# A change to a kernel

A Trainium2 kernel in raw Bass. Each change is traced through the code before it is run; then its result is given, and at the end why.

## The inputs

From the reference program:

~~~python
D_MODEL = 1024
BATCH = 1
SEQ = 1024
DEPTH = 1
DEC_BATCH = 8
DEC_SEQ = 4
PAST_LEN = 8192
PAGE_SIZE = 128
H_A = 4
DV_A = D_MODEL // H_A
DK_A = DV_A // 2
QK_A = H_A * DK_A
CONV_W = 4
H_B = 4
DV_B = D_MODEL // H_B
DK_B = DV_B // 2
QK_B = H_B * DK_B
GLA_RANK = 16
GLA_TAU = 16.0
CHUNK = 64
D_FF = ((8 * D_MODEL // 3 + 255) // 256) * 256
EPS = 1e-6
SPLIT_SIZES = (2 * QK_A, H_A * DV_A, H_A * DV_A, H_A, H_A,
               QK_B, QK_B, H_B * DV_B, H_B * DV_B, GLA_RANK,
               D_MODEL, D_MODEL)
N_IN = 2 * QK_A + 2 * H_A * DV_A + 2 * H_A + 2 * QK_B + 2 * H_B * DV_B + GLA_RANK + 2 * D_MODEL
kernel_name = "hybrid_mlstm_gla_adaln_step"
_drawn_inputs = setup_inputs
def setup_inputs(seed: int = 0) -> dict:
    key = jax.random.key(seed)
    ks = jax.random.split(key, 32)
    nrm = jax.random.normal
    D = D_MODEL
    inp = {}
    inp["x_prompt"] = nrm(ks[0], (BATCH, SEQ, D), jnp.float32)
    inp["x_sample"] = nrm(ks[1], (DEC_BATCH, DEC_SEQ, D), jnp.float32)
    inp["state_conv"] = nrm(ks[2], (DEPTH, DEC_BATCH, CONV_W - 1, 2 * QK_A), jnp.float32)
    inp["state_C"] = 0.1 * nrm(ks[3], (DEPTH, DEC_BATCH, H_A, DK_A, DV_A), jnp.float32)
    inp["state_n"] = nrm(ks[4], (DEPTH, DEC_BATCH, H_A, DK_A), jnp.float32)
    inp["state_m"] = 0.5 * nrm(ks[5], (DEPTH, DEC_BATCH, H_A), jnp.float32)
    inp["state_S"] = (DK_B ** -0.5) * nrm(ks[6], (DEPTH, DEC_BATCH, H_B, DK_B, DV_B), jnp.float32)
    inp["c_prompt"] = nrm(ks[7], (BATCH, D), jnp.float32)
    inp["c_sample"] = nrm(ks[8], (DEC_BATCH, D), jnp.float32)
    inp["g_norm1"] = 1.0 + 0.05 * nrm(ks[9], (DEPTH, D), jnp.float32)
    inp["g_norm2"] = 1.0 + 0.05 * nrm(ks[10], (DEPTH, D), jnp.float32)
    inp["w_ada"] = 0.5 * D ** -0.5 * nrm(ks[11], (DEPTH, D, 6 * D), jnp.float32)
    inp["b_ada"] = 0.02 * nrm(ks[12], (DEPTH, 6 * D), jnp.float32)
    inp["w_in"] = D ** -0.5 * nrm(ks[13], (DEPTH, D, N_IN), jnp.float32)
    inp["conv_w"] = 0.5 * nrm(ks[14], (DEPTH, CONV_W, 2 * QK_A), jnp.float32)
    inp["conv_b"] = 0.02 * nrm(ks[15], (DEPTH, 2 * QK_A), jnp.float32)
    inp["b_igate"] = 0.1 * nrm(ks[16], (DEPTH, H_A), jnp.float32)
    inp["b_fgate"] = jnp.linspace(3.0, 6.0, H_A, dtype=jnp.float32)[None, :] + 0.1 * nrm(ks[17], (DEPTH, H_A), jnp.float32)
    inp["g_head_a"] = 1.0 + 0.05 * nrm(ks[18], (DEPTH, H_A, DV_A), jnp.float32)
    inp["w_alpha"] = GLA_RANK ** -0.5 * nrm(ks[19], (DEPTH, GLA_RANK, QK_B), jnp.float32)
    inp["b_alpha"] = 2.0 + 0.1 * nrm(ks[20], (DEPTH, QK_B), jnp.float32)
    inp["g_head_b"] = 1.0 + 0.05 * nrm(ks[21], (DEPTH, H_B, DV_B), jnp.float32)
    inp["w_out"] = D ** -0.5 * nrm(ks[22], (DEPTH, D, D), jnp.float32)
    inp["w_ffn_gate"] = D ** -0.5 * nrm(ks[23], (DEPTH, D, D_FF), jnp.float32)
    inp["w_ffn_up"] = D ** -0.5 * nrm(ks[24], (DEPTH, D, D_FF), jnp.float32)
    inp["w_ffn_down"] = D_FF ** -0.5 * nrm(ks[25], (DEPTH, D_FF, D), jnp.float32)
    inp["g_final"] = 1.0 + 0.05 * nrm(ks[26], (D,), jnp.float32)
    return inp
def setup_inputs(seed=0):
    import zlib
    import numpy as np
    out = dict(_drawn_inputs(seed))
    spreads = {}
    factors = {'g_head_a': 7.318, 'g_head_b': 5.242, 'g_norm2': 3.851}
    for name, (base, spread) in spreads.items():
        noise = np.random.default_rng([zlib.crc32(name.encode()), seed]).standard_normal(out[name].shape)
        drawn = base * np.exp(spread * noise) if base else spread * noise
        out[name] = __import__('jax').numpy.asarray(drawn.astype(out[name].dtype))
    for name, factor in factors.items():
        out[name] = (out[name] * factor).astype(out[name].dtype)
    return out
~~~

## The kernel

This version passes the check below. Parts that the changes do not touch are left out, as marked.

~~~python
from contextlib import ExitStack
import concourse.bass as bass
from concourse import mybir
F32 = mybir.dt.float32
F32R = mybir.dt.float32r
BF16 = mybir.dt.bfloat16
U8 = mybir.dt.uint8
ALU = mybir.AluOpType
ACT = mybir.ActivationFunctionType
P = 128
D = 1024
KC = D // P
SEQ = 1024
NSEQ, SLEN = 8, 4
NS = NSEQ * SLEN
T = SEQ + NS
NC = SEQ // P
NT = NC + 1
H, DK, DV = 4, 128, 256
VX = DV + 1
W4 = 4
RANK = 16
FF = 2816
FT = FF // P
EPS = 1e-6
QSCALE = DK ** -0.5
TAU = 16.0
BIG = 1e30
NPC = 3
PC = T // NPC
NCOND = 1 + NSEQ
ZP = SEQ + W4 - 1
ZS = SLEN + W4 - 1
ZN = ZP + NSEQ * ZS
ZO = ZN - (W4 - 1)
KEEP = (W4 - 1) * NCOND
QK = H * DK
C_QA, C_KA = 0, QK
C_VA = 2 * QK
C_OA = C_VA + H * DV
C_IF = C_OA + H * DV
C_QB = C_IF + 2 * H
C_KB = C_QB + QK
C_VB = C_KB + QK
C_RB = C_VB + H * DV
C_LR = C_RB + H * DV
C_GA = C_LR + RANK
C_GB = C_GA + D
V_BADA = 0
V_G1 = V_BADA + 6 * KC
V_G2 = V_G1 + KC
V_CW = V_G2 + KC
V_CB = V_CW + W4 * KC
V_HA = V_CB + KC
V_HB = V_HA + KC
V_AL = V_HB + KC
NV = V_AL + H
LEVELS = [64, 32, 16, 8, 4, 2, 1]
NL = len(LEVELS) + 1
ROW_A, ROW_W, ROW_L = 0, 32, 64
def wait(e, sem, v):
    if not (isinstance(v, int) and v <= 0):
        e.wait_ge(sem, v)
class Steps:
    def __init__(self, engine, sem, per=0):
        self.e, self.sem, self.per, self.base, self.n, self.i = engine, sem, per, None, 0, 0
    def turn(self, i):
        if self.per:
            if self.base is None:
                self.base = self.n
            self.i, self.n = i, 0
    def value(self):
        return self.i * self.per + ((self.base or 0) + self.n)
    def did(self, ins):
        ins.then_inc(self.sem, 1)
        self.n += 1
        return self.n
    def link(self, ins):
        self.did(ins)
        self.e.wait_ge(self.sem, self.value())
def bc(ap, n):
    return ap.to_broadcast(list(ap.shape[:-1]) + [n])
def mid(ap, n):
    return ap.unsqueeze(1).to_broadcast([ap.shape[0], n, ap.shape[1]])
def setup_phase(nc, g, a):
    with ExitStack() as ctx:
        sb = lambda n, s, d=F32: ctx.enter_context(nc.sbuf_tensor(n, s, d))
        sem = lambda n: ctx.enter_context(nc.semaphore(n))
        NX = 4
        xs = sb("x_rows", [P, NX, D])
        X = sb("x_turned_rows", [P, KC, T])
# ... lines 92 to 95 left out
        NW, KH, NA = 3, 2, 4
# ... lines 97 to 104 left out
        NTMP = 4
# ... lines 106 to 118 left out
        SMALLB, ADAB = g.ps[4], g.ps[5]
        O_V, O_C, O_N, O_S = 0, P, P + KC * NCOND, P + KC * NCOND + NSEQ * H
        def turned(t, b):
            n = P if t < NC else NS
            return g.ps[(2 * t + b) % 4][:, :].rearrange("p (k t) -> p k t", t=P)[:, :, 0:n]
        JO = (0, 2, 1, 3)
        PARTS = [(0, 512), (512, 512), (SEQ, NS)]
        with nc.Block() as block:
            @block.sync
            def _(sp):
                def small(dst, src):
                    sp.dma_start(dst, src).then_inc(s_small, 16)
                small(vr[V_BADA:V_G1, :], a["b_ada"].rearrange("o (r c) -> (o r) c", c=P))
                small(vr[V_G1:V_G2, :], a["g_norm1"].rearrange("o (r c) -> (o r) c", c=P))
# ... lines 133 to 171 left out
                def keep(v, base, pattern, chan, fill=0.0, op=ge):
                    st.link(pool.affine_select(out=v, in_=v, compare_op=op, fill=fill, base=base,
                                               pattern=pattern, channel_multiplier=chan))
# ... lines 175 to 233 left out
                def ada_columns(j):
                    pe.wait_ge(s_arow, JO.index(j) + 1)
                    for n in range(4 * j, 4 * j + 4):
                        last = pe.transpose(ADAB[:, n * NCOND:(n + 1) * NCOND], ar[:, n * P:(n + 1) * P], g.ident[0:NCOND, 0:NCOND])
                    return last
# ... lines 239 to 299 left out
                def row(n):
                    dve.wait_ge(s_adau, KH * (n + 1))
                    dve.tensor_copy(ar[:, JO[n] * 512:(JO[n] + 1) * 512], g.ps[6 + n % 2][0:NCOND, :]).then_inc(s_arow, 1)
                def normed(k):
                    if k >= NTMP:
                        dve.wait_ge(s_lov if k % 2 else s_lo, (k - NTMP) // 2 + 1)
                    for b, (c0, m) in enumerate(PARTS):
                        ins = dve.tensor_tensor(tmp[:, k % NTMP, c0:c0 + m], X[:, k, c0:c0 + m], g.ps[b][:, 0:m], ALU.mult)
                    ins.then_inc(s_xn, 1)
                def affine(c):
                    dve.wait_ge(s_ada, c + 1)
                    four = slice(4 * c, 4 * c + 4)
                    for base in (0, KC):
                        n0 = base + 4 * c
                        st.did(dve.tensor_tensor(g.ada[:, n0:n0 + 4, :], ADAB[:, n0 * NCOND:(n0 + 4) * NCOND].rearrange("p (n c) -> p n c", c=NCOND),
                                                 bc(g.vec[:, n0:n0 + 4].unsqueeze(2), NCOND), ALU.add))
                    dve.wait_ge(s_dve, st.value())
                    st.link(dve.scalar_tensor_tensor(am[:, four, :], g.ada[:, KC + 4 * c:KC + 4 * c + 4, :], 1.0,
                                                     bc(g.vec[:, V_G1 + 4 * c:V_G1 + 4 * c + 4].unsqueeze(2), NCOND), ALU.add, ALU.mult))
                def lower(k):
                    dve.wait_ge(s_hi, k + 1)
                    dve.tensor_tensor(g.Hl[:, k, :], tmp[:, k % NTMP, :], g.Hh[:, k, :].bitcast(F32), ALU.subtract).then_inc(s_lov, 1)
                def shifted(k):
                    dve.wait_ge(s_xn, k + 1)
                    h = tmp[:, k % NTMP, :]
                    v = h[:, SEQ:T].rearrange("p (b r) -> p b r", r=SLEN)
                    st.did(dve.tensor_tensor(v, v, bc(am[:, k, 1:NCOND].unsqueeze(2), SLEN), ALU.mult))
                    st.did(dve.tensor_scalar(h[:, 0:SEQ], h[:, 0:SEQ], am[:, k, 0:1], g.ada[:, k, 0:1], ALU.mult, ALU.add))
                    dve.wait_ge(s_dve, st.value())
                    dve.tensor_tensor(v, v, bc(g.ada[:, k, 1:NCOND].unsqueeze(2), SLEN), ALU.add).then_inc(s_ht, 1)
# ... lines 330 to 354 left out
TILES = {"S": ["small", "q", "v0", "k", "v1"],
# ... lines 356 to 358 left out
NS_TILES, NW_TILES = len(TILES["S"]), len(TILES["A"])
COLUMN = {("A", "q"): (C_QB, DK), ("A", "k"): (C_KB, DK), ("A", "v"): (C_VB, DV), ("A", "o"): (C_OA, DV), ("A", "g"): (C_GA, DV),
          ("B", "q"): (C_QA, DK), ("B", "k"): (C_KA, DK), ("B", "v"): (C_VA, DV), ("B", "o"): (C_RB, DV), ("B", "g"): (C_GB, DV)}
CHAIN = [f"chunk{c}" for c in range(NC)]
SAMPLE = [f"sample{b}" for b in range(NSEQ)]
AT_SLOT = {
# ... lines 365 to 388 left out
USES = {"decay": 3, "scores": 3, "interq": 3, "keys": 3, "vt0": 3, "vt1": 3, "sample_out": 1, "turn0": 3, "turn1": 3,
        "alpha": 3, "rows_t": 3, **{s: 2 for s in CHAIN}, **{s: 1 for s in SAMPLE}, **{f"ada{q}": 1 for q in range(4)},
        **{f"level{l}": 1 + (l >= NL - 3) + (l == NL - 1) for l in range(NL)}}
def timeline(w):
    out, stages = [], sorted(AT_SLOT[w], key=lambda x: x[1])
    for s in range(6 * len(TILES[w])):
        out.append(("piece", s // 6, s // 3 % 2, s % 3))
        out += [(n,) for n, at in stages if at == s]
    assert len([x for x in out if len(x) == 1]) == len(stages)
    return out
TIMELINE = {w: timeline(w) for w in TILES}
USE = {w: {} for w in TILES}
NUSE = {}
# ... lines 402 to 408 left out
BEGUN = 1
NRB = 4
def uses_before(w, i, n):
    b = n % NRB
    mine = lambda w, m: sum(1 for x in range(m) if x % NRB == b)
    total, own = NUSE["S"], mine("S", NUSE["S"])
    if w == "S":
        return n, mine("S", n)
    total, own = total + i * (NUSE["A"] + NUSE["B"]), own + i * (mine("A", NUSE["A"]) + mine("B", NUSE["B"]))
    if w in "BL":
        total, own = total + NUSE["A"], own + mine("A", NUSE["A"])
    return total + n, own + mine(w, n)
def tile_index(w, i, l):
    return l if w == "S" else i * 2 * NW_TILES + (NS_TILES + l + (NW_TILES if w in "BL" else 0))
def after(w, i, l, h, by):
    l, h = l + (h + by) // 2, (h + by) % 2
    while l >= len(TILES[w]):
        l -= len(TILES[w])
        if w == "L":
            return None
        if w == "B":
            w, i = "A", i + 1
        else:
            w, i = ("A" if w == "S" else "L" if isinstance(i, int) and i == H - 1 else "B"), i
    return w, i, l, h
def static(i, per, k, n):
    assert per % n == 0
    return k % n, i * (per // n) + k // n
NEARLY = 5
RAW = 4
def w_half(w_in, w, i, l, h):
    name = TILES[w][l]
    base, step = COLUMN["B" if w in "SL" else w, name[0]]
    head = 0 if w == "S" else i + 1 if w == "B" and name[0] in "qkv" else i
    return w_in[:, 4 * h:4 * h + 4, bass.ds(head * step + (base + (P if name[1:] == "1" else 0)), P)]
def mixer_phase(nc, g, a, loops=True):
    with ExitStack() as ctx:
        sb = lambda n, s, d=F32: ctx.enter_context(nc.sbuf_tensor(n, s, d))
        sem = lambda n: ctx.enter_context(nc.semaphore(n))
        SPL = 2
# ... lines 449 to 451 left out
        Q = [g.early[:, 0, 0:T], sb("q_b", [P, T])]
        K = [g.early[:, 1, 0:T], sb("k_b", [P, T])]
        V = [sb("v_a", [P, NT, VX]), sb("v_b", [P, NT, VX])]
        VS, Z, CV = g.early[:, 2, 0:T], g.early[:, 3, :], g.early[:, 4, :]
        G = sb("gate", [P, 2, T])
        TG = sb("gate_t", [P, T])
        AT = sb("scores_t", [P, T])
        QD = sb("q_decayed", [P, T])
        KD = sb("k_decayed", [P, NT * P])
        TA = sb("temp_a", [P, T])
        TB = sb("temp_b", [P, T])
        ST = sb("sample_state", [P, NSEQ, VX])
        SS = sb("state", [P, 2, VX])
        M = sb("mix", [P, 2, T])
        HS = sb("sample_heads", [P, VX])
        QM = sb("q_masked", [P, NSEQ, NS])
# ... lines 468 to 508 left out
        def half(w, i, l, h):
            per = 4 * NW_TILES
            if w == "S":
                k, j = 2 * l + h, 0
            else:
                k, j = 2 * (NS_TILES + l + (NW_TILES if isB(w) else 0)) + h, i
            r, turns = static(j, per, k, RAW)
            s, _ = static(j, per, k, SPL)
            return r, s, turns, j * per + k
        def piece(w, i, l, c):
            per = 3 * 2 * NW_TILES
            if w == "S":
                k, j = 3 * l + c, 0
            else:
                k, j = 3 * (NS_TILES + l + (NW_TILES if isB(w) else 0)) + c, i
            return static(j, per, k, 4)
        def two(w, i, per=1, first=0):
            return i * (2 * per) + (first + (per if isB(w) else 0))
        def span(c):
            return c * PC, PC
        def wait_piece(e, w, i, l, c):
            if c < 2:
                t = tile_index(w, i, l)
                e.wait_ge(s_piece, t * 2 + (c + 1))
            else:
                e.wait_ge(s_used, half(w, i, l, 1)[3] + 1)
        def wait_evacuated(e, w, i, l):
            b, turns = piece(w, i, l, NPC - 1)
            e.wait_ge(s_pfree[b], turns + 1)
        def wait_use(e, w, i, n):
            e.wait_ge(s_full, uses_before(w, i, n)[0] + 1)
        def apart(e):
            e.nop(nofuse=True)
        def wait_read_use(e, w, i, n):
            e.wait_ge(s_free[n % NRB], uses_before(w, i, n)[1] + 1)
        def wait_read(e, w, i, stage):
            wait_read_use(e, w, i, USE[w][stage] + USES[stage] - 1)
        RB = lambda n: g.ps[4 + n % NRB]
        free = lambda n: s_free[n % NRB]
        PARTS = [(0, 512), (512, 512), (SEQ, NS)]
        def chunks(v):
            return v[:, 0:SEQ].rearrange("p (c t) -> p c t", t=P)
        HP = P // 2
        def halves(v, l, right):
            hs = LEVELS[l]
            return v.rearrange("p (n w) -> p n w", w=2 * hs)[:, :, hs * right:hs * (1 + right)]
        def seqs(v):
            return v[:, SEQ:T].rearrange("p (b t) -> p b t", t=SLEN)
        def run(engine, turn, body):
            body("S", 0)
            if loops:
                with engine.Fori(0, H - 1) as i:
                    body("A", i)
                    body("B", i)
            else:
                for i in range(H - 1):
                    body("A", i)
                    body("B", i)
            body("A", H - 1)
            body("L", H - 1)
        with nc.Block() as block:
            @block.sync
            def _(sp):
                def load_half(w, i, l, h):
                    r, _, turns, before = half(w, i, l, h)
                    sp.wait_ge(s_lo, before - (RAW - 1))
                    sp.dma_start(raw[:, r], w_half(w_in, w, i, l, h)).then_inc(s_w[r], 16)
                small = [(bif[:, 0:1], a["b_igate"].rearrange("o h -> h o")), (bif[:, 1:2], a["b_fgate"].rearrange("o h -> h o")),
                         (m0[:, :], a["state_m"][0].rearrange("b h -> h b")), (wal[64:64 + RANK, :], a["w_alpha"][0])]
                sp.nop().then_inc(s_sts, BEGUN)
                sp.nop().then_inc(s_mst, BEGUN)
                for dst, src in small:
                    sp.dma_start(dst, src, allow_slow_non_contiguous=True).then_inc(s_small, 16)
                def window(w, i):
                    for x in TIMELINE[w]:
# ... lines 584 to 588 left out
                        elif x[0].startswith("ada_load"):
                            q = int(x[0][-1])
                            n = two(w, i, 4) + q
                            wait_use(sp, w, i, USE[w][f"ada{q - 1}"] if q else 0)
                            sp.dma_start(wad[:, :, :], w_ada[:, :, bass.ds(n * P + 2 * D, P)]).then_inc(s_adl, 16)
                            if q == 0:
# ... lines 595 to 597 left out
                                src = a["state_S"] if isB(w) else a["state_C"]
                                sp.dma_start(ST[:, :, 0:DV], src[0, :, bass.ds(i, 1)].rearrange("b h d v -> d (h b) v")).then_inc(s_stl, 16)
                        elif x[0] == "level1" and w == "L":
                            wait_use(sp, w, i, USE[w]["level1"])
# ... lines 602 to 609 left out
                        elif x[0] == "rows_t":
                            sp.wait_ge(s_rows, 1)
                            sp.dma_start(a["m_p"][0].rearrange("o h -> h o"), me[:, 1, NC - 1:NC], allow_slow_non_contiguous=True).then_inc(s_small, 16)
                            sp.dma_start(a["m_s"][0].rearrange("b h -> h b"), me[:, 1, NC:2 * NC], allow_slow_non_contiguous=True).then_inc(s_small, 16)
                    if w == "L":
                        for j in range(2):
# ... lines 616 to 625 left out
            def _(pe):
                def mm_piece(w, i, l, h, c):
# ... lines 628 to 631 left out
                    if h == 0:
                        wait(pe, s_pfree[b], turns)
                    c0, n = span(c)
                    for m, (x, y) in enumerate(((Wh, g.Hh), (Wh, g.Hl), (Wl, g.Hh))):
# ... lines 636 to 648 left out
                    def use(n):
                        wait(pe, free(n), uses_before(w, i, n)[1])
                        return RB(n)
                    def full(ins):
                        ins.then_inc(s_full, 1)
                    def scores(n, kk, qq, samples=True):
                        for b in range(2):
                            bank = use(n + b)
                            for c in range(4 * b, 4 * b + 4):
                                last = pe.matmul(bank[:, (c % 4) * P:(c % 4 + 1) * P], kk[:, c * P:(c + 1) * P],
                                                 qq[:, c * P:(c + 1) * P], start=True, stop=True)
                            full(last)
                        if samples:
                            bank = use(n + 2)
                            apart(pe)
                            full(pe.matmul(bank[0:NS, 0:NS], kk[:, SEQ:T], qq[:, SEQ:T], start=True, stop=True))
                    def turned(n, src):
                        for b in range(2):
                            bank = use(n + b)
                            for c in range(4 * b, 4 * b + 4):
                                last = pe.transpose(bank[:, (c % 4) * P:(c % 4 + 1) * P], src[:, c * P:(c + 1) * P], g.ident[:, :])
                            full(last)
                        full(pe.transpose(use(n + 2)[0:NS, 0:P], src[:, SEQ:T], g.ident[:, :]))
# ... lines 672 to 779 left out
            def _(act):
                def split_hi(w, i, l, h):
                    r, s, turns, before = half(w, i, l, h)
                    act.wait_ge(s_w[r], turns * 16 + (16 + (32 if r < 2 else 0)))
                    wait(act, s_used, before - (SPL - 1))
                    act.activation(Wh[:, s], raw[:, r], ACT.Copy).then_inc(s_hi, 1)
                def evacuate(w, i, l, c):
                    name = TILES[w][l]
# ... lines 788 to 794 left out
                    conv = name in ("q", "k") and w in "SB"
                    if name == "small":
                        act.activation(M[0:H, 0, c0:c0 + n], src[0:H], ACT.Copy)
                        act.activation(M[0:H, 1, c0:c0 + n], src[32:32 + H], ACT.Copy)
                        last = act.activation(rows[64:64 + RANK, c0:c0 + n], src[64:64 + RANK], ACT.Copy)
                    elif conv:
                        if c == 0:
                            nth = (0 if w == "S" else i * 2 + 2) + (1 if name == "k" else 0)
                            wait(act, s_silu, nth)
                        last = act.activation(Z[:, W4 - 1 + c0:W4 - 1 + c0 + cut], src[:, 0:cut], ACT.Copy)
                        if last_c:
                            z = Z[:, ZP:ZN].rearrange("p (b t) -> p b t", t=ZS)[:, :, W4 - 1:ZS]
                            last = act.activation(z, src[:, cut:n].rearrange("p (b t) -> p b t", t=SLEN), ACT.Copy)
                    elif name in ("q", "k"):
                        last = act.activation((Q if name == "q" else K)[1][:, c0:c0 + n], src, ACT.Copy,
                                              scale=QSCALE if name == "q" else 1.0)
                    elif name[0] == "v":
                        last = act.activation(VS[:, c0:c0 + n], src, ACT.Copy)
                    elif name[0] == "o":
# ... lines 814 to 832 left out
                def window(w, i):
# ... lines 834 to 836 left out
                    for x in TIMELINE[w]:
# ... lines 838 to 863 left out
                        elif name in ("vt0", "vt1"):
                            j = int(name[2])
                            dst = V[0 if w in "SB" else 1]
                            for b in range(2):
                                wait_use(act, w, i, n + b)
                                act.activation(dst[:, 4 * b:4 * b + 4, j * P:(j + 1) * P],
                                               RB(n + b)[:, :].rearrange("p (c d) -> p c d", d=P), ACT.Copy).then_inc(free(n + b), 1)
                            wait_use(act, w, i, n + 2)
                            act.activation(dst[0:NS, NC, j * P:(j + 1) * P], RB(n + 2)[0:NS, 0:P], ACT.Copy).then_inc(free(n + 2), 1)
                        elif name == "decay":
                            act.wait_ge(s_warg, i + 1)
# ... lines 875 to 895 left out
                        elif name == "keys" and isB(w):
                            for b in range(2):
                                wait_use(act, w, i, n + b)
                                act.activation(KD[:, 512 * b:512 * b + 512], RB(n + b)[:, :], ACT.Copy).then_inc(free(n + b), 1)
                            wait_use(act, w, i, n + 2)
                            act.activation(KD[0:NS, SEQ:SEQ + P], RB(n + 2)[0:NS, 0:P], ACT.Copy).then_inc(free(n + 2), 1)
                        elif name in CHAIN or name == "sample_out":
                            c = CHAIN.index(name) if name in CHAIN else NC
# ... lines 904 to 906 left out
                            wait_use(act, w, i, u)
                            act.activation(dst, RB(u)[0:m, 0:vw], ACT.Copy).then_inc(s_hc, 1)
                            act.wait_ge(s_hc, two(w, i, NT) + (c + 1))
                            act.activation(RB(u)[0:m, 0:DV], RB(u)[0:m, 0:DV], ACT.Square,
# ... lines 911 to 914 left out
                def level_exp(act, w, i, l):
                    hs = LEVELS[l]
                    top = T if hs <= SLEN // 2 else SEQ
                    act.wait_ge(s_d, i * NL + (l + 1))
                    e = TB[:, 0:top].rearrange("p (n w) -> p n w", w=2 * hs)
                    act.activation(e[:, :, hs:2 * hs], e[:, :, hs:2 * hs], ACT.Exp, scale=1.0 / TAU)
                    act.activation(e[:, :, 0:hs], e[:, :, 0:hs], ACT.Exp, scale=-1.0 / TAU).then_inc(s_E, 1)
# ... lines 922 to 928 left out
                def split_lo(w, i, l, h):
                    _, s, _, before = half(w, i, l, h)
                    r = half(w, i, l, h)[0]
                    pool.wait_ge(s_hi, before + 1)
                    wait(pool, s_used, before - (SPL - 1))
                    pool.tensor_tensor(Wl[:, s], raw[:, r], Wh[:, s].bitcast(F32), ALU.subtract).then_inc(s_lo, 1)
# ... lines 935 to 974 left out
            def _(dve):
# ... lines 976 to 980 left out
                def conv(kt):
                    z = Z[:, ZP:ZN].rearrange("p (b t) -> p b t", t=ZS)
                    dve.memset(Z[:, 0:W4 - 1], 0.0)
                    dve.tensor_copy(z[:, :, 0:W4 - 1], g.sconvT[:, bass.ds(kt, 1), :].rearrange("p k (b j) -> p (k b) j", j=W4 - 1))
                    dve.tensor_copy(g.pk[:, bass.ds(kt, 1), 0:W4 - 1].rearrange("p k j -> p (k j)"), Z[:, SEQ:ZP])
                    link(dve.tensor_copy(g.pk[:, bass.ds(kt, 1), W4 - 1:KEEP].rearrange("p k (b j) -> p (k b) j", j=W4 - 1),
                                         z[:, :, SLEN:ZS]))
                    col = lambda v: g.vec[:, bass.ds(v + kt, 1)]
                    link(dve.tensor_scalar(CV[:, 0:ZO], Z[:, 0:ZO], col(V_CW), col(V_CB), ALU.mult, ALU.add))
                    did(dve.scalar_tensor_tensor(CV[:, 0:ZO], Z[:, 1:1 + ZO], col(V_CW + KC), CV[:, 0:ZO], ALU.mult, ALU.add))
                def taps(kt):
                    col = lambda v: g.vec[:, bass.ds(v + kt, 1)]
                    dve.wait_ge(s_dve, st.value())
                    link(dve.scalar_tensor_tensor(CV[:, 0:ZO], Z[:, 2:2 + ZO], col(V_CW + 2 * KC), CV[:, 0:ZO], ALU.mult, ALU.add))
                    dve.scalar_tensor_tensor(CV[:, 0:ZO], Z[:, 3:3 + ZO], col(V_CW + 3 * KC), CV[:, 0:ZO], ALU.mult, ALU.add).then_inc(s_cv, 1)
                def silu(m, dst, f):
                    dve.wait_ge(s_th, m)
                    link(dve.tensor_scalar(Z[:, 0:ZO], Z[:, 0:ZO], 1.0, 0.5 * f, ALU.add, ALU.mult))
                    dve.tensor_tensor(dst[:, 0:SEQ], Z[:, 0:SEQ], CV[:, 0:SEQ], ALU.mult)
                    tail = lambda v: v[:, ZP:ZN].rearrange("p (b t) -> p b t", t=ZS)[:, :, 0:SLEN]
                    dve.tensor_tensor(seqs(dst), tail(Z), tail(CV), ALU.mult).then_inc(s_silu, 1)
# ... lines 1002 to 1209 left out
                def level_diff(l, i):
                    hs = LEVELS[l]
                    top = T if hs <= SLEN // 2 else SEQ
                    b = TA[:, 0:top].rearrange("p (n w) -> p n w", w=2 * hs)
                    dve.tensor_tensor(TB[:, 0:top].rearrange("p (n w) -> p n w", w=2 * hs), b, bc(b[:, :, hs - 1:hs], 2 * hs),
                                      ALU.subtract).then_inc(s_d, 1)
                def rows_stage():
                    I, X, LF, B_, MM = M[0:H, 0, :], M[0:H, 1, :], AT[0:H, :], QD[0:H, :], TA[0:H, :]
# ... lines 1218 to 1249 left out
NBLK = FT // 2
def ffn_phase(nc, g, a, loops=True):
    with ExitStack() as ctx:
        sb = lambda n, s, d=F32: ctx.enter_context(nc.sbuf_tensor(n, s, d))
        sem = lambda n: ctx.enter_context(nc.semaphore(n))
        RING = 4
# ... lines 1256 to 1258 left out
        X = sb("x_t", [P, KC, T])
        NXR = 4
        OT = sb("y_rows", [P, NXR, D])
        SQ, SQT, TH, SG, AC = (g.early[:, m, 0:T] for m in range(NEARLY))
# ... lines 1263 to 1266 left out
        stm = sb("sample_temp", [P, NS])
# ... lines 1268 to 1270 left out
        GF = SQT
        def mixed(m):
            return g.early[:, m, 0:T] if m < NEARLY else Ah[:, (m - NEARLY) // 2, (m - NEARLY) % 2, :].bitcast(F32)
# ... lines 1274 to 1276 left out
        s_pf = [sem(f"f_bank_free{n}") for n in range(4)]
        s_ml, s_xl = [sem(f"mix_loaded{m}") for m in range(NEARLY, KC)], [sem(f"x_loaded{m}") for m in range(4)]
        s_mh, s_mlo, s_mlv = sem("mix_hi"), sem("mix_lo"), sem("mix_lo_by_vector")
        s_sq, s_sum, s_ms, s_rt, s_rd, s_rb = sem("squares_summed"), sem("norm2_sums"), sem("norm2_ms"), sem("norm2_sqrt"), sem("norm2_rows"), sem("norm2_bcast")
# ... lines 1281 to 1286 left out
        s_stm = sem("samples_gated")
# ... lines 1288 to 1293 left out
        LOOP = (NBLK - 1) // 2
        HALVES = {"out": 2, "proj": 8, "down": 4}
        PIECES = {"out": 3, "proj": 12, "down": 24}
        SIGNAL = {"out": 2, "proj": 8, "down": 22}
        class Place:
            def __init__(self, j, steps_before, in_turn):
                tot = lambda d, names: sum(d[x] for x in names)
                pre = ["out"] * KC + ["proj"]
                turn = ["proj", "down"] * 2
                n = lambda d: (tot(d, turn), tot(d, (pre if in_turn is not None else steps_before)) + tot(d, turn[:in_turn or 0]))
                self.j = j
                self.halves, self.pieces, self.fulls = n(HALVES), n(PIECES), n(SIGNAL)
            def half(self, k):
                per, base = self.halves
                s, turns = static(self.j, per, base + k, RING)
                return s, turns, self.j * per + (base + k)
            def piece(self, k):
                per, base = self.pieces
                return static(self.j, per, base + k, 4)
            def full(self, k):
                per, base = self.fulls
                return self.j * per + (base + k)
        def out_place(n):
            return Place(0, ["out"] * n, None)
        def run(engine, step):
            for n in range(KC):
                step("out", n, 0, out_place(n))
            step("norm2", 0, 0, None)
            step("proj", 0, 0, Place(0, ["out"] * KC, None))
            def turn(j):
                step("proj", j * 2 + 1, 1, Place(j, None, 0))
                step("down", j * 2, 0, Place(j, None, 1))
                step("proj", j * 2 + 2, 0, Place(j, None, 2))
                step("down", j * 2 + 1, 1, Place(j, None, 3))
            if loops:
                with engine.Fori(0, LOOP) as j:
                    turn(j)
            else:
                for j in range(LOOP):
                    turn(j)
            step("down", NBLK - 1, 0, Place(LOOP, None, 0))
        def source(kind, b, k):
            if kind == "out":
                return w_out[:, 4 * k:4 * k + 4, bass.ds(b * P, P)]
            if kind == "proj":
                t, h = k // 2, k % 2
                src = w_gate if t % 2 == 0 else w_up
                return src[:, 4 * h:4 * h + 4, bass.ds(b * (2 * P) + (t // 2) * P, P)]
            n0, f = k // 2, k % 2
            rows = w_down[bass.ds(b * (2 * P) + f * P, P), 512 * n0:512 * n0 + 512]
            return rows.rearrange("p (n c) -> p n c", c=P)
        def span(c):
            return c * PC, PC
        def ahead(split, pl, t):
            for k in (2 * t, 2 * t + 1):
                split(pl, k)
        def is_last(b):
            return isinstance(b, int) and b == NBLK - 1
        def wait_full(e, kind, pl, k):
            if kind == "down":
                nh, r = k // 12, k % 12
                if r == 11:
                    e.wait_ge(s_used, pl.half(2 * nh + 1)[2] + 1)
                else:
                    e.wait_ge(s_piece, pl.full(11 * nh + r) + 1)
            else:
                t, c = k // 3, k % 3
                if c == 2:
                    e.wait_ge(s_used, pl.half(2 * t + 1)[2] + 1)
                else:
                    e.wait_ge(s_piece, pl.full(2 * t + c) + 1)
        MISC = g.ps[4:8]
        ENDB = g.ps[4:8] + g.ps[0:4]
        NE = len(ENDB) // 2
        PARTS = [(0, 512), (512, 512), (SEQ, NS)]
        seqv = lambda v: v.rearrange("p (b t) -> p b t", t=SLEN)
        with nc.Block() as block:
            @block.sync
            def _(sp):
# ... lines 1373 to 1380 left out
                def step(kind, b, par, pl):
                    if kind == "norm2":
                        return
                    if kind == "out" and b == 1:
                        sp.wait_ge(s_cc, 2)
                        sp.dma_start(a["conv_p"].rearrange("o b j c -> (o b j) c"), co[0:W4 - 1, :]).then_inc(s_out, 16)
                        sp.dma_start(a["conv_s"].rearrange("o b j c -> (o b j) c"), co[W4 - 1:KEEP, :]).then_inc(s_out, 16)
                        sp.dma_start(a["n_p"].rearrange("o b h d -> (o b h) d"), stn[0:H, :]).then_inc(s_out, 16)
                        sp.dma_start(a["n_s"].rearrange("o b h d -> (o b h) d"), stn[H:H * NCOND, :]).then_inc(s_out, 16)
# ... lines 1390 to 1409 left out
            def _(pe):
                def tile3(pl, t, mix=False, first=False):
                    for h in range(2):
# ... lines 1413 to 1418 left out
                        for c in range(NPC):
                            bnk, turns = pl.piece(3 * t + c)
                            if h == 0:
                                wait(pe, s_pf[bnk], turns)
                            c0, n = span(c)
                            for m, (x, y) in enumerate(((Wh, g.Hh), (Wh, g.Hl), (Wl, g.Hh))):
# ... lines 1425 to 1439 left out
                def step(kind, b, par, pl):
# ... lines 1441 to 1445 left out
                    elif kind == "down":
                        pe.wait_ge(s_al, b * 6 + 6)
                        for nh in range(2):
# ... lines 1449 to 1453 left out
                            for r in range(12):
                                n, c = r // 3, r % 3
                                bnk, turns = pl.piece(12 * nh + r)
                                wait(pe, s_pf[bnk], turns)
                                c0, w = span(c)
                                for f in range(2):
# ... lines 1460 to 1466 left out
                    elif kind == "norm2":
# ... lines 1468 to 1470 left out
                        for b, (c0, m) in enumerate(PARTS):
                            pe.matmul(MISC[b][0:1, 0:m], g.ones[:, 0:1], SQ[:, c0:c0 + m], start=True, stop=False)
                            pe.matmul(MISC[b][0:1, 0:m], g.ones[:, 0:1], SG[:, c0:c0 + m], start=False, stop=True).then_inc(s_row, 1)
                        pe.wait_ge(s_rowc, len(PARTS))
                        for t in range(NT):
# ... lines 1476 to 1479 left out
                        for b, (c0, m) in enumerate(PARTS):
                            n = P if b < 2 else NS
                            pe.matmul(MISC[b][:, 0:m], g.ones[0:n, :], SQ[0:n, c0:c0 + m], start=True, stop=True).then_inc(s_rb, 1)
                for half_ in range(2):
                    for k in range(4):
                        kk = 4 * half_ + k
                        last = pe.transpose(MISC[half_][0:KEEP, k * P:(k + 1) * P], g.pk[:, kk, :], g.ident[:, :])
                pe.transpose(MISC[2][0:H * NCOND, 0:P], g.nout[:, :], g.ident[:, :]).then_inc(s_co, 1)
                run(pe, step)
                lastp = Place(LOOP, None, 0)
                bnk, turns = lastp.piece(23)
                pe.wait_ge(s_pf[bnk], turns + 1)
                for t in range(NT):
                    n = P if t < NC else NS
                    for b in range(2):
                        if t >= NE and b == 0:
                            pe.wait_ge(s_fo, t - NE + 1)
                        for k in range(4):
                            last = pe.transpose(ENDB[2 * (t % NE) + b][0:n, k * P:(k + 1) * P], X[:, 4 * b + k, t * P:t * P + n], g.ident[:, :])
                        last.then_inc(s_ft, 1)
            @block.scalar
            def _(act):
                def hi(pl, k):
                    s, turns, before = pl.half(k)
                    act.wait_ge(s_w[s], turns * 16 + 16)
                    wait(act, s_used, before - (RING - 1))
                    act.activation(Wh[:, s], raw[:, s], ACT.Copy).then_inc(s_hi, 1)
                def step(kind, b, par, pl):
                    if kind == "out":
                        ahead(hi, pl, 1)
                    elif kind == "norm2":
                        for b, (c0, m) in enumerate(PARTS):
                            act.wait_ge(s_row, b + 1)
                            act.activation(TH[0:1, c0:c0 + m], MISC[b][0:1, 0:m], ACT.Copy).then_inc(s_rowc, 1)
                        act.wait_ge(s_ms, 1)
                        act.activation(small[:, 1, :], small[:, 0, :], ACT.Sqrt).then_inc(s_rt, 1)
                        for k in range(KC):
                            act.wait_ge(s_h, k + 1)
                            act.activation(g.Hh[:, k, :], (SQT, TH, SG)[k % 3][:, :], ACT.Copy).then_inc(s_hh, 1)
                    elif kind == "proj":
                        for t in range(4):
# ... lines 1521 to 1529 left out
                def gate(b, f, pl):
                    for c in range(NPC):
                        wait_full(act, "proj", pl, 6 * f + c)
                        bnk, _ = pl.piece(6 * f + c)
                        c0, w = span(c)
                        act.activation(TH[:, c0:c0 + w], g.ps[bnk][:, 0:w], ACT.Tanh, scale=0.5).then_inc(s_th, 1)
                def up(b, f, par, pl):
                    for c in range(NPC):
                        bnk, turns = pl.piece(6 * f + 3 + c)
                        act.wait_ge(s_pf[bnk], turns + 1)
                        c0, w = span(c)
                        act.activation(Ah[:, par, f, c0:c0 + w], AC[:, c0:c0 + w], ACT.Copy).then_inc(s_ah, 1)
                for m in range(KC):
                    if m == 2:
# ... lines 1544 to 1546 left out
                    if m >= NEARLY:
                        act.wait_ge(s_ml[m - NEARLY], 16)
                    act.activation(g.Hh[:, m, :], mixed(m), ACT.Copy).then_inc(s_mh, 1)
                run(act, step)
                for t in range(NT + 1):
# ... lines 1552 to 1561 left out
                        act.activation(fss[:, t - 1, 2:3], fss[:, t - 1, 2:3], ACT.Sqrt).then_inc(s_fr, 1)
            @block.gpsimd
            def _(pool):
                def lo(pl, k):
                    s, _, before = pl.half(k)
                    pool.wait_ge(s_hi, before + 1)
                    wait(pool, s_used, before - (RING - 1))
                    pool.tensor_tensor(Wl[:, s], raw[:, s], Wh[:, s].bitcast(F32), ALU.subtract).then_inc(s_lo, 1)
                def squares(n):
                    bnk, turns = out_place(n).piece(2)
                    pool.wait_ge(s_pf[bnk], turns + 1)
                    if n == 0:
                        pool.tensor_tensor(SQ[:, :], X[:, 0, :], X[:, 0, :], ALU.mult).then_inc(s_sq, 1)
                    else:
                        pool.wait_ge(s_sq, n)
                        st.link(pool.tensor_tensor(SQT[:, :], X[:, n, :], X[:, n, :], ALU.mult))
                        pool.tensor_tensor(SQ[:, :], SQ[:, :], SQT[:, :], ALU.add).then_inc(s_sq, 1)
                def step(kind, b, par, pl):
                    if kind == "out":
                        ahead(lo, pl, 1)
# ... lines 1582 to 1609 left out
            def _(dve):
                st = Steps(dve, s_dve)
                link, did = st.link, st.did
                def step(kind, b, par, pl):
                    if kind == "out":
                        if b % 2 == 0:
                            dve.wait_ge(s_xl[b // 2], 16)
                        for c in range(NPC):
                            if c == NPC - 1:
                                samples("out", pl, c, b, 2 * KC, b + 1)
                            add_prompt("out", pl, c, b, c, 2 * KC)
                    elif kind == "norm2":
                        dve.wait_ge(s_stm, 2 * KC)
                        bnk, turns = out_place(KC - 1).piece(NPC - 1)
                        dve.wait_ge(s_pf[bnk], turns + 1)
                        dve.tensor_tensor(SG[:, :], X[:, KC - 1, :], X[:, KC - 1, :], ALU.mult).then_inc(s_sql, 1)
                        dve.wait_ge(s_sum, 1)
                        sums = MISC[3][:, 64:64 + 2 * NT].rearrange("p (t o) -> p t o", o=2)
                        dve.tensor_scalar(small[:, 0, 0:NC], sums[:, 0:NC, 0], 1.0 / D, EPS, ALU.mult, ALU.add)
                        dve.tensor_scalar(small[0:NS, 0, NC:NT], sums[0:NS, NC:NT, 0], 1.0 / D, EPS, ALU.mult, ALU.add).then_inc(s_ms, 1)
# ... lines 1630 to 1637 left out
                        for k in range(KC):
# ... lines 1639 to 1647 left out
                            dve.tensor_scalar(t[:, 0:SEQ], t[:, 0:SEQ], g.ada[:, 3 * KC + k, 0:1], None, ALU.add)
                            dve.tensor_tensor(v, v, bc(g.ada[:, 3 * KC + k, 1:NCOND].unsqueeze(2), SLEN), ALU.add).then_inc(s_h, 1)
                    elif kind == "proj":
                        for f in range(2):
                            n = b * 6 + 3 * f
                            for c in range(NPC):
# ... lines 1654 to 1656 left out
                                dve.scalar_tensor_tensor(SG[:, c0:c0 + w], TH[:, c0:c0 + w], 1.0, g.ps[bnk][:, 0:w],
                                                         ALU.add, ALU.mult).then_inc(s_pf[bnk], 1)
                            for c in range(NPC):
                                c0, w = span(c)
                                bnk, _ = pl.piece(6 * f + 3 + c)
                                gb, gt = pl.piece(6 * f + c)
                                wait_full(dve, "proj", pl, 6 * f + 3 + c)
                                dve.wait_ge(s_pf[gb], gt + 1)
                                wait(dve, s_al, n - 3 + (c + 1))
                                dve.scalar_tensor_tensor(AC[:, c0:c0 + w], SG[:, c0:c0 + w], 0.5, g.ps[bnk][:, 0:w],
                                                         ALU.mult, ALU.mult).then_inc(s_pf[bnk], 1)
                    else:
                        for k in range(24):
                            n, c = 4 * (k // 12) + k % 12 // 3, k % 3
                            if c == NPC - 1:
                                samples("down", pl, k, n, 5 * KC, b * KC + (KC + n + 1))
                            add_prompt("down", pl, k, n, c, 5 * KC)
                def add_prompt(kind, pl, k, n, c, vec):
                    wait_full(dve, kind, pl, k)
                    bnk, _ = pl.piece(k)
                    c0, w = span(c)
                    m = min(w, SEQ - c0)
                    dve.scalar_tensor_tensor(X[:, n, c0:c0 + m], g.ps[bnk][:, 0:m], g.ada[:, vec + n, 0:1], X[:, n, c0:c0 + m],
                                             ALU.mult, ALU.add).then_inc(s_pf[bnk], 1)
                def samples(kind, pl, k, n, vec, count):
                    wait_full(dve, kind, pl, k)
                    bnk, _ = pl.piece(k)
                    wait(dve, s_stm, count * 2 - 2)
                    dve.tensor_tensor(seqv(stm[:, :]), seqv(g.ps[bnk][:, PC - NS:PC]), bc(g.ada[:, vec + n, 1:NCOND].unsqueeze(2), SLEN),
                                      ALU.mult).then_inc(s_stm, 1)
                    dve.wait_ge(s_stm, count * 2 - 1)
                    dve.tensor_tensor(X[:, n, SEQ:T], X[:, n, SEQ:T], stm[:, :], ALU.add).then_inc(s_stm, 1)
                def rows_out(t):
                    n = P if t < NC else NS
                    dve.wait_ge(s_fr, t + 1)
                    link(dve.reciprocal(fss[:, t, 3:4], fss[:, t, 2:3]))
                    if t == 0:
                        dve.wait_ge(s_out, 16 * 4)
                    if t >= NXR:
                        dve.wait_ge(s_y[t % NXR], 16 * (t // NXR))
                    for b in range(2):
                        ins = dve.scalar_tensor_tensor(OT[0:n, t % NXR, 512 * b:512 * b + 512], ENDB[2 * (t % NE) + b][0:n, :], fss[0:n, t, 3:4],
                                                       GF[0:n, 512 * b:512 * b + 512], ALU.mult, ALU.mult)
                    ins.then_inc(s_fo, 1)
# ... lines 1701 to 1723 left out
def build(nc, a, outs, loops=True):
# ... lines 1725 to 1727 left out
    g.x_d = nc.dram_tensor("x_scratch", (P, KC, T), F32, kind="Internal").ap()
    g.mix_d = nc.dram_tensor("mix_scratch", (P, KC, T), F32, kind="Internal").ap()
    with ExitStack() as ctx:
        sb = lambda n, s, d=F32: ctx.enter_context(nc.sbuf_tensor(n, s, d))
        g.ps = [ctx.enter_context(nc.psum_tensor(f"bank{n}", [P, 512], F32)) for n in range(8)]
# ... lines 1733 to 1742 left out
        g.vec = sb("vectors", [P, P])
        g.cT = sb("c_t", [P, KC, NCOND])
        g.ada = sb("ada", [P, 6 * KC, NCOND])
# ... lines 1746 to 1750 left out
        g.s_early = ctx.enter_context(nc.semaphore("mix_loaded_early"))
        g.raw = sb("w_raw", [P, RAW, 4, P])
        g.s_w = [ctx.enter_context(nc.semaphore(f"w_loaded{n}")) for n in range(RAW)]
# ... lines 1754 to 1756 left out
DVE_PER = 34
LOOPS = True
_INS = ["x_prompt", "x_sample", "state_conv", "state_C", "state_n", "state_m", "state_S", "c_prompt", "c_sample",
        "g_norm1", "g_norm2", "w_ada", "b_ada", "w_in", "conv_w", "conv_b", "b_igate", "b_fgate", "g_head_a",
        "w_alpha", "b_alpha", "g_head_b", "w_out", "w_ffn_gate", "w_ffn_up", "w_ffn_down", "g_final"]
_OUTS = [("y_prompt", (1, SEQ, D)), ("y_sample", (NSEQ, SLEN, D)),
# ... lines 1763 to 1766 left out
def kernel(**inputs):
# ... lines 1768 to 1772 left out
    for name in _INS:
        x = _np.ascontiguousarray(inputs[name])
        arrays[f"in_{name}"] = x
        args[name] = nc.dram_tensor(f"in_{name}", x.shape, F32, kind="ExternalInput").ap()
    for name, shape in _OUTS:
        outs[name] = nc.dram_tensor(f"out_{name}", shape, F32, kind="ExternalOutput").ap()
# ... lines 1779 to 1782 left out
~~~

## The check

Each version is built for the chip and then run in the instruction-level simulator with its race detector on. The run must end, and the outputs must be finite and agree with the reference within bounds. A version can fail by a data race, a semaphore race, a deadlock, NaN or inf, wrong values, a read of memory that it has not written, or a refusal by the build. The simulator fills memory that was never written with NaN and refuses most reads of bytes that still belong to an earlier tile.

## Change 1, to the kernel above

~~~diff
--- before.py
+++ after.py
@@ -525,7 +525,7 @@
         def two(w, i, per=1, first=0):
             return i * (2 * per) + (first + (per if isB(w) else 0))
         def span(c):
-            return c * PC, PC
+            return c * P * 4, (P * 4, P * 4, NS)[c]
         def wait_piece(e, w, i, l, c):
             if c < 2:
                 t = tile_index(w, i, l)
@@ -801,7 +801,8 @@
                         if c == 0:
                             nth = (0 if w == "S" else i * 2 + 2) + (1 if name == "k" else 0)
                             wait(act, s_silu, nth)
-                        last = act.activation(Z[:, W4 - 1 + c0:W4 - 1 + c0 + cut], src[:, 0:cut], ACT.Copy)
+                        if cut:
+                            last = act.activation(Z[:, W4 - 1 + c0:W4 - 1 + c0 + cut], src[:, 0:cut], ACT.Copy)
                         if last_c:
                             z = Z[:, ZP:ZN].rearrange("p (b t) -> p b t", t=ZS)[:, :, W4 - 1:ZS]
                             last = act.activation(z, src[:, cut:n].rearrange("p (b t) -> p b t", t=SLEN), ACT.Copy)
@@ -1343,7 +1344,7 @@
             rows = w_down[bass.ds(b * (2 * P) + f * P, P), 512 * n0:512 * n0 + 512]
             return rows.rearrange("p (n c) -> p n c", c=P)
         def span(c):
-            return c * PC, PC
+            return c * P * 4, (P * 4, P * 4, NS)[c]
         def ahead(split, pl, t):
             for k in (2 * t, 2 * t + 1):
                 split(pl, k)
@@ -1617,7 +1618,8 @@
                         for c in range(NPC):
                             if c == NPC - 1:
                                 samples("out", pl, c, b, 2 * KC, b + 1)
-                            add_prompt("out", pl, c, b, c, 2 * KC)
+                            else:
+                                add_prompt("out", pl, c, b, c, 2 * KC)
                     elif kind == "norm2":
                         dve.wait_ge(s_stm, 2 * KC)
                         bnk, turns = out_place(KC - 1).piece(NPC - 1)
@@ -1670,21 +1672,22 @@
                             n, c = 4 * (k // 12) + k % 12 // 3, k % 3
                             if c == NPC - 1:
                                 samples("down", pl, k, n, 5 * KC, b * KC + (KC + n + 1))
-                            add_prompt("down", pl, k, n, c, 5 * KC)
+                            else:
+                                add_prompt("down", pl, k, n, c, 5 * KC)
                 def add_prompt(kind, pl, k, n, c, vec):
                     wait_full(dve, kind, pl, k)
                     bnk, _ = pl.piece(k)
                     c0, w = span(c)
-                    m = min(w, SEQ - c0)
-                    dve.scalar_tensor_tensor(X[:, n, c0:c0 + m], g.ps[bnk][:, 0:m], g.ada[:, vec + n, 0:1], X[:, n, c0:c0 + m],
+                    dve.scalar_tensor_tensor(X[:, n, c0:c0 + w], g.ps[bnk][:, 0:w], g.ada[:, vec + n, 0:1], X[:, n, c0:c0 + w],
                                              ALU.mult, ALU.add).then_inc(s_pf[bnk], 1)
                 def samples(kind, pl, k, n, vec, count):
                     wait_full(dve, kind, pl, k)
                     bnk, _ = pl.piece(k)
                     wait(dve, s_stm, count * 2 - 2)
-                    dve.tensor_tensor(seqv(stm[:, :]), seqv(g.ps[bnk][:, PC - NS:PC]), bc(g.ada[:, vec + n, 1:NCOND].unsqueeze(2), SLEN),
+                    dve.tensor_tensor(seqv(stm[:, :]), seqv(g.ps[bnk][:, 0:NS]), bc(g.ada[:, vec + n, 1:NCOND].unsqueeze(2), SLEN),
                                       ALU.mult).then_inc(s_stm, 1)
                     dve.wait_ge(s_stm, count * 2 - 1)
+                    dve.nop(nofuse=True).then_inc(s_pf[bnk], 1)
                     dve.tensor_tensor(X[:, n, SEQ:T], X[:, n, SEQ:T], stm[:, :], ALU.add).then_inc(s_stm, 1)
                 def rows_out(t):
                     n = P if t < NC else NS
~~~

### Trace

1. The diff, hunk by hunk.
 - Mixer `span`: from (352c, 352) to (0,512), (512,512), (1024,32). It touches banks `g.ps[0:4]` and the columns of Z, M, rows, Q, K and VS.
 - `evacuate`: the prompt copy into Z is guarded by `if cut:`.
 - FFN `span`: the same new spans, for TH, SG, AC, Ah and X.
 - "out" step on vector: the last piece calls only `samples`.
 - "down" step on vector: likewise.
 - `add_prompt`: width is w, and the clip `min(w, SEQ - c0)` goes.
 - `samples`: reads bank columns 0:32 instead of 320:352. A new `dve.nop(nofuse=True).then_inc(s_pf[bnk], 1)` stands between the wait on `s_stm` and the add into `X[:, n, SEQ:T]`.

2. Spans and bank size. T = 1056 and 512+512+32 = 1056, so the columns are covered once each. A piece of 512 fp32 is 2048 bytes, one whole PSUM bank, which the Trainium skill's PSUM page gives as the limit for one matmul output. Piece counts stay at three per tile (NPC = 3), so `piece`, `half`, `s_piece` and `s_used` keep their numbers. `mm_piece` and `tile3` are partly left out; their printed parts take `c0, n = span(c)` and name no PC. No printed line breaks here.

3. `evacuate`: does `last` always get a value for conv tiles? The lines defining `cut` and `last_c` are left out. The printed `src[:, cut:n].rearrange("p (b t) -> p b t", t=SLEN)` needs n − cut = 32 on the last piece, hence cut = 0 when n = 32, and the guard skips an empty copy. The sample copy then sets `last`. For c = 0 the copy writes Z[:, 3:515], for c = 1 Z[:, 515:1027], and ZP = 1027. Together they fill exactly the old prompt range. The guard holds up.

4. Mixer "small" copies use `src[0:H]`, with `src` defined in left-out lines, and destinations `c0:c0 + n`. If `src` is cut to n columns, the shapes agree. The "o" branch is left out and supports no finding.

5. FFN gate and up. ACT writes TH[:, c0:c0+w] with Tanh, and vector reads the same span into SG, then writes AC, and ACT copies AC to Ah. Producer and consumer use one `span(c)`, so each dependency stays inside one piece. For c = 2 the width is 32 columns of the bank, which the matmul wrote. Nothing crosses pieces.

6. `add_prompt` without the clip. It is now called only for c = 0 and 1, so it covers X columns 0:512 and 512:1024, and none of the sample columns. In "down", k % 3 = 2 goes to `samples` for k = 2, 5, ..., 23; the other sixteen go to `add_prompt`. Increments of `s_pf[bnk]` remain one per piece: `add_prompt` gives it for two pieces, the new nop for the third. A missing increment would have hung PE, and none is missing.

7. `samples`: is the bank freed too early? The read is `seqv(g.ps[bnk][:, 0:NS])`, which increments `s_stm` on completion; `dve.wait_ge(s_stm, count * 2 - 1)` precedes the nop. For "out" b = 0, count = 1: wait for 1, then the nop. The bank read has completed, so PE may overwrite the bank. As a bank-free signal it is right.

8. `s_pf` has other readers, though. What did the old increment promise? Formerly for c = 2 the order on vector was: multiply into stm, wait, add into X[:, n, SEQ:T], then `add_prompt` with the increment. An increment for piece 2 followed the whole of X[:, n, :]. Now the nop increments before the sample add is issued, and the sample add signals only `s_stm`.

9. First reader, `squares(n)` on gpsimd: `bnk, turns = out_place(n).piece(2)`, then `pool.wait_ge(s_pf[bnk], turns + 1)`, then `X[:, n, :]` read in full, columns 1024:1056 included. Trip n = 0: piece 2 is bank 2, turn 0, so the wait is for `s_pf[2]` >= 1. Earlier pieces 0 and 1 use banks 0 and 1, so the nop of n = 0 is precisely the first increment of bank 2. Gpsimd may then run `tensor_tensor(SQ[:, :], X[:, 0, :], X[:, 0, :], ...)` while vector runs `tensor_tensor(X[:, 0, SEQ:T], ...)`. Trip n = 3: piece 11 is bank 3, turn 2; bank 3's earlier uses are pieces 3 and 7, so the wait for 3 is met by the nop of n = 3. Trip n = 6: piece 20, bank 0, turn 5, wait for 6, again that tile's nop.

10. Does anything else order that pair? `squares` additionally waits only for `s_sq` >= n, which is gpsimd's own. In step "out", `ahead(lo, pl, 1)` waits on `s_hi` and `s_used`. At step b, `before` is 2b+2 and 2b+3, so `s_used` reaches 2b: tiles 0..b−1 are multiplied. PE's last piece of tile b−1, number 3b−1, needed the release of piece 3b−5, which is tile b−2, c = 1. That puts only the sample add of tile b−3 behind it. The call line of `squares` is left out, but a call on tile b or b−1 gains no order from this. No `s_stm` wait appears in `squares`. The pair stands unordered on the printed lines.

11. Vector in "norm2": `dve.wait_ge(s_stm, 2 * KC)` waits for all 16 sample signals before reading X[:, 7, :]. That read is covered.

12. PE at the end: `pe.wait_ge(s_pf[bnk], turns + 1)` for piece 23 is also met by a nop before the add into X[:, 7, SEQ:T]. Sample columns are transposed only at t = 8, after `pe.wait_ge(s_fo, 5)`. `s_fo` comes from `rows_out` on vector, issued after that add, and the Trainium skill says VectorE's queue is strict FIFO. t = 0..7 read prompt columns, whose adds precede the nop. This one closes.

13. stm reuse: `wait(dve, s_stm, count * 2 - 2)` still requires the preceding sample add to complete before the next write of stm. The nop needs no operand, and its neighbours are unharmed.

14. Weighing. Bank sizes, counts and the end transposes hold. The fault is the early release: the write of X[:, n, SEQ:T] on vector against the read of X[:, n, :] on gpsimd in `squares`, from n = 0. It depends on no unlucky timing for a detector that follows ordering. Wrong squares could follow for the sample rows, but the unordered access is met first. The remaining doubt is the left-out part of the gpsimd step. A data race is expected.

Verdict before the run: it fails with a data race (chance of passing: 8 in 100).

### Result

The version failed with a data race.

~~~text
RaceCondition: Single-core race (core 0)
READ(x_t) without proper synchronization with prior op WRITE(x_t) which is DVE instruction #786, but this READ is only synchronized with DVE instructions through #785.
Prior Instruction I-11370 : DVE TensorTensor out=[dt.float32@x_t_set+1024:[[8448, 128], [1, 32]]] in=[dt.float32@x_t_set+1024:[[8448, 128], [1, 32]], dt.float32@sample_temp_set:[[32, 128], [1, 32]]] op=AluOpType.add  update:S[samples_gated]++1
Current Instruction I-11023 :  PL TensorTensor wait:S[f_bank_free2]>=1 out=[dt.float32@early_set:[[5415, 128], [1, 1056]]] in=[dt.float32@x_t_set:[[8448, 128], [1, 1056]], dt.float32@x_t_set:[[8448, 128], [1, 1056]]] op=AluOpType.mult  update:S[squares_summed]++1
~~~

## Trying a fix

Steps 8 and 9 found it. Instruction I-11370 is the add into X[:, 0, SEQ:T] that raises `samples_gated`; I-11023 is the multiply of `squares(0)`, admitted by `f_bank_free2` >= 1, which the early `dve.nop` supplies. The release must follow the completed add, as before, which serves every reader of `s_pf`.

~~~diff
--- before.py
+++ after.py
@@ -1688,6 +1688,7 @@
                                       ALU.mult).then_inc(s_stm, 1)
                     dve.wait_ge(s_stm, count * 2 - 1)
+                    dve.tensor_tensor(X[:, n, SEQ:T], X[:, n, SEQ:T], stm[:, :], ALU.add).then_inc(s_stm, 1)
+                    dve.wait_ge(s_stm, count * 2)
                     dve.nop(nofuse=True).then_inc(s_pf[bnk], 1)
-                    dve.tensor_tensor(X[:, n, SEQ:T], X[:, n, SEQ:T], stm[:, :], ALU.add).then_inc(s_stm, 1)
                 def rows_out(t):
                     n = P if t < NC else NS
~~~

The add raises `s_stm` to `count * 2`, and the new wait holds the nop until then, so `s_pf[bnk]` again promises all columns of X[:, n, :]. Moving the nop alone would not do, since a sequencer instruction does not wait for the add to complete. The wait depends only on vector's own earlier instruction, so it cannot deadlock, and each piece still gives one release. A later fault behind the left-out lines, with the new spans, is the remaining risk. Chance of passing: 87 in 100.

The patched version passed the check.

The pass confirms that the release after the completed sample add orders the reported pair; the patched version was not run on a chip. It cures the fault. The bank, already read by the multiply, is again held through the add, so PE's chance to refill it meanwhile is given up, and vector waits for its own add. A wait in `squares` for `s_stm` >= 2 * (n + 1) would mend the reported pair at its reader.

## Why change 1 failed

A semaphore orders only what precedes its increment; this comes from the code and the message. Before the change, the increment for piece 2 sat on `add_prompt`, issued on vector after the sample add, so it told both that the bank was read and that X was finished.

A chip could be harmed too: the Trainium skill calls unsynchronized access by independent engines a real hazard, and norm2's sample sums could use stale values (not run).

The trace in hindsight. The forecast was right. Steps 8 and 9 decided it. Recounts hold: pieces 11 and 20 give banks 3 and 0, turns 2 and 5; `s_fo` is 8 − 4 + 1 = 5.

Step 10 is slightly false: "additionally waits only for `s_sq` >= n". For n > 0 the printed `st.link` also waits, on its own semaphore after the multiply that writes SQT; it orders nothing against vector, so the finding stands.

Step 3's cut, step 4's `src` and step 12's call of `rows_out` rested on left-out lines. The result settles step 10's doubt about the call of `squares`, for tile 0. The patched version's pass shows no second fault behind the first.

To carry over. When an increment moves earlier to free a PSUM bank, list every waiter on that semaphore, and check for each that all the accesses it relies on, those to SBUF included, still complete before the increment, or that another wait orders them.
